# A change to a kernel

A Trainium2 kernel in raw Bass. Each change is traced through the code before it is run; then its result is given, and at the end why.

## The inputs

From the reference program:

~~~python
D_MODEL = 1024
BATCH = 1
SEQ = 512
DEPTH = 1
HEAD_DIM = 64
GRID_W = 64
NA_HEADS = 8
NA_WIN_ROWS = 8
NA_WIN_COLS = 16
NA_QCOL_BLOCK = 16
NA_KCOL_BLOCK = NA_QCOL_BLOCK + NA_WIN_COLS
DIL_CONFIGS = ((128, 1), (512, 4), (2048, 16))
DIL_HEADS_PER_GROUP = 4
DIL_N_GROUPS = len(DIL_CONFIGS)
DIL_QBLOCK = 64
ROT_DIM = HEAD_DIM // 4
ROPE_THETA = 500000.0
NA_WIDTH = NA_HEADS * HEAD_DIM
DIL_WIDTH = DIL_N_GROUPS * DIL_HEADS_PER_GROUP * HEAD_DIM
DIL_OUT_WIDTH = DIL_HEADS_PER_GROUP * HEAD_DIM
IN_WIDTH = 3 * NA_WIDTH + 3 * DIL_WIDTH + 2 * D_MODEL
PEER_HEADS = 8
PEER_NKEYS = 128
PEER_NEXPERTS = PEER_NKEYS * PEER_NKEYS
PEER_QDIM = 256
PEER_TOPK = 16
PEER_CHUNK = 256
PLE_DIM = 256
RMS_EPS = 1e-6
DEPTH_2 = 2
CHUNK = 64
N_EVEN = (DEPTH_2 + 1) // 2
N_ODD = DEPTH_2 // 2
DIFF_HEADS = 4
DIFF_HEAD_DIM = 64
DIFF_V_DIM = 2 * DIFF_HEAD_DIM
DIFF_WIDTH = DIFF_HEADS * DIFF_V_DIM
Q_BLOCK = 128
POOL_WINDOWS = (2, 4, 8, 16)
POOL_GROUPS = len(POOL_WINDOWS)
def setup_inputs(seed=0):
    out = dict(first_inputs(seed))
    for name, value in second_inputs(seed + 1).items():
        if name != "x":
            out[name + "_2"] = value
    return out
def setup_inputs(seed=0):
    import zlib
    import numpy as np
    out = dict(_drawn_inputs(seed))
    spreads = {}
    factors = {'qk_norm_dil': 2.931,
     'norm_ple': 3.419,
     'norm_final_2': 8.08,
     'ab_lambda_2': 3.387,
     'ab_subln_2': 5.201,
     'gla_b_gk_2': 3.288,
     'gla_norm_2': 27.522,
     'norm_ffn_2': 3.887}
    for name, (base, spread) in spreads.items():
        noise = np.random.default_rng([zlib.crc32(name.encode()), seed]).standard_normal(out[name].shape)
        drawn = base * np.exp(spread * noise) if base else spread * noise
        out[name] = jnp.asarray(drawn.astype(out[name].dtype))
    for name, factor in factors.items():
        out[name] = (out[name] * factor).astype(out[name].dtype)
    return out
~~~

## The kernel

This version passes the check below. Parts that the changes do not touch are left out, as marked.

~~~python
from contextlib import ExitStack
import concourse.bass as bass
from concourse import mybir
import numpy as np
F32 = mybir.dt.float32
F32R = mybir.dt.float32r
U32 = mybir.dt.uint32
I32 = mybir.dt.int32
ACT = mybir.ActivationFunctionType
ALU = mybir.AluOpType
AX = mybir.AxisListType
P = 128
T = 512
D = 1024
DC = D // P
# ... lines 16 to 18 left out
RING = 4
# ... lines 20 to 27 left out
DIL0, DIFF0 = 16, 32
# ... lines 29 to 45 left out
T_PLE = T_V + 128
T_AB = T_PLE + 10
T_ABO = T_AB + 16
# ... lines 49 to 63 left out
H_CAT = 40
# ... lines 65 to 84 left out
M_ID, M_D, M_256, M_128, M_64, M_ROT = range(6)
# ... lines 86 to 94 left out
def cat_chunk(n):
    return n // 2 + 4 * (n % 2)
# ... lines 97 to 151 left out
def program(nc, a, out, gates):
    with ExitStack() as ctx:
        sems = {}
        def S(name):
            if name not in sems:
                sems[name] = ctx.enter_context(nc.semaphore(name))
            return sems[name]
# ... lines 159 to 165 left out
        hS = sb("hS", [P, 2, DC, T], F32R)
        ring_at = nc.sbuf_base
        ring = sb("ring", [P, RING, DC, P])
        rhigh = sb("rhigh", [P, RING, DC, P], F32R)
# ... lines 170 to 177 left out
        pb = ctx.enter_context(nc.psum_tensor("pb", [P, 8, 512], F32))
        rlow = over(ring_at, 0, [P, RING, DC, P], F32R)
        def mat(n):
            return mats[:, n, :]
        def col(c):
            return small[:, c:c + 1]
        class Area:
            def __init__(self, at=0):
                self.at = at
            def take(self, *dims, dt=F32):
                size = int(np.prod(dims))
                if dt is F32R:
                    v = over(arena_at, self.at, [P, *dims], dt)
                    self.at += size
                    return v[tuple(slice(None) for _ in range(len(dims) + 1))]
                v = arena[:, self.at:self.at + size]
                self.at += size
                assert self.at <= ARENA, self.at
                if dt is not F32:
                    v = v.bitcast(dt)
                if len(dims) == 1:
                    return v
                names = "abcd"[:len(dims)]
                left = " ".join(names)
                return v.rearrange(f"p ({left}) -> p {left}", **dict(zip(names[1:], dims[1:])))
# ... lines 203 to 218 left out
        hu = [Area(at).take(DC, T, dt=F32R) for at in (at_blk, at_bias)]
        dil12 = A.take(256)
        at_work = A.at
        ropet = A.take(2, T)
        A.at = at_work
# ... lines 224 to 229 stand in the diff
        mt = B.take(2, 2, T)
        acts = nc.dram_tensor("acts", (NK, P, T), F32, kind="Internal").ap()
        actS = Area().take(2, 2, 8, T, dt=F32R)
        ga = Area(2 * 2 * 8 * T).take(2, T)
# ... lines 234 to 266 left out
        F = Area()
        dq = F.take(4, T)
        dk = F.take(4, T)
        dv = F.take(4, T)
        du = F.take(4, T)
        dot = F.take(4, T)
# ... lines 273 to 279 stand in the diff
        lam = F.take(8)
        lamp = F.take(2, HD)
        G = Area()
        lq = G.take(GH, T)
# ... lines 284 to 309 left out
        def _(sp):
# ... lines 311 to 313 left out
            def tile(n, src):
                if n >= RING:
                    sp.wait_ge(S("tile_done"), n - RING + 1)
                sp.dma_start(ring[:, n % RING, :, :], src).then_inc(S(f"w{n % RING}"), 16)
# ... lines 318 to 336 left out
            sp.wait_ge(S("at_max"), 4)
            sp.dma_start(nabias[:, 0, :, :], a["rpb"][2]).then_inc(S("bias2_in"), 16)
            sp.wait_ge(S("at_max"), 16)
# ... lines 340 to 375 left out
            def out_tile(g, j, r):
                n = T_V + 16 * j + r
                sp.wait_ge(S("tile_done"), g * 16 + (n - RING + 1))
                src = a["ev"][bass.ds(g * 16 + (16 * j + r // 8 * 8), 8), :, r % 8, :]
                sp.dma_start(ring[:, n % RING, :, :], src.rearrange("k p o -> p k o"))\
                    .then_inc(S(f"w{n % RING}"), 16)
# ... lines 382 to 407 left out
            sp.dma_start(poolc, a["c_pool"].partition_broadcast(P)).then_inc(S("pool_in"), 16)
            sp.dma_start(poolw, a["poolw"]).then_inc(S("pool_in"), 16)
            sp.dma_start(diffm, a["c_diff"]).then_inc(S("diff_in"), 16)
            tiles(T_AB + 8, T_AB + 24, W_AB + 8)
# ... lines 412 to 429 left out
        def _(gp):
            def split(s, n, g=0, step=0):
                gp.wait_ge(S("w_high"), g * step + rounded(n))
                gp.tensor_tensor(rlow[:, s, :, :], ring[:, s, :, :], rhigh[:, s, :, :].bitcast(F32),
                                 ALU.subtract).then_inc(S("w_split"), 1)
            def splits(n0, n1):
                turns = (n1 - n0) // RING
                if turns > 1:
                    with gp.Fori(0, turns) as g:
                        for n in range(n0, n0 + RING):
                            split(n % RING, n, g, RING)
                    n0 += turns * RING
                for n in range(n0, n1):
                    split(n % RING, n)
            def keep(n):
                gp.wait_ge(S(f"w{n % RING}"), 16 * (n // RING + 1))
                gp.wait_ge(S("w_split"), n)
                gp.sem_inc(S("w_split"), 1)
            splits(0, T_GATE)
            for o in range(DC):
                splits(T_GATE + 3 * o, T_GATE + 3 * o + 2)
                keep(T_GATE + 3 * o + 2)
            splits(T_OUT, T_QUERY)
            splits(T_QUERY, T_PLE)
# ... lines 454 to 464 stand in the diff
                    d2 = ptmp[:, lvl % 2, :]
                    gp.tensor_copy(d2[:, 0:w], src[:, 0:w])
                    gp.tensor_tensor(d2[:, w:T], src[:, w:T], src[:, 0:T - w], ALU.add).then_inc(S("pool_a"), 1)
                    n += 1
                    gp.wait_ge(S("pool_a"), n)
                    src = d2
                gp.tensor_tensor(src, src, poolc[:, gi, :], ALU.mult).then_inc(S("pool_b"), 1)
# ... lines 472 to 477 stand in the diff
        def _(pe):
            mm = pe.matmul
            def three(dst, a_high, a_low, b_high, b_low, start, stop):
                mm(dst, a_high, b_high, start=start, stop=False)
                mm(dst, a_high, b_low, start=False, stop=False)
                return mm(dst, a_low, b_high, start=False, stop=stop)
            def slot(n):
                pe.wait_ge(S("w_split"), n + 1)
                return n % RING
            def norm(k):
                if k == 3:
                    pe.wait_ge(S("x_upd"), X_PLE)
                for c in range(DC):
                    pe.wait_ge(S("sq_done"), 8 * k + c + 1)
                    mm(pb[:, MS_BANK[k], :], mat(M_D), sq[:, c % 2, :], start=c == 0, stop=c == DC - 1)\
                        .then_inc(S("sq_used"), 1)
            def linear(n, bank, h=hS, hwait=None, chunks=range(DC)):
                w = slot(n)
                for i, c in enumerate(chunks):
                    if hwait is not None:
                        pe.wait_ge(S("h_done"), hwait + i + 1)
                    m = three(pb[:, bank, :], rhigh[:, w, c, :], rlow[:, w, c, :], h[:, 0, c, :], h[:, 1, c, :],
                              i == 0, i == DC - 1)
                m.then_inc(S("tile_done"), 1)
            def by_token(dst, n, tokens, h=(hS[:, 0, :, :], hS[:, 1, :, :])):
                slot(n)
                slot(n + 1)
                s0 = n % RING
                dst = dst.rearrange("p (s o) -> p s o", o=P)
                for c in range(DC):
                    m = three(dst, h[0][:, c, tokens], h[1][:, c, tokens], rhigh[:, s0:s0 + 2, c, :],
                              rlow[:, s0:s0 + 2, c, :], c == 0, c == DC - 1)
# ... lines 510 to 514 left out
            for i in range(22):
                if i < 20:
                    if i >= 3:
                        pe.wait_ge(S("qk_normed"), max(i - 3, 1))
                    linear(T_QKNA + i, QK_BANK[i % 4], hwait=0 if i == 0 else None)
                if 1 <= i <= 20:
# ... lines 521 to 523 left out
                    mm(pb[:, 2 + (i - 1) % 2, :], mat(M_64), sq[:, (i - 1) % 2, :], start=True, stop=True)\
                        .then_inc(S("qk_ms"), 1)
                if i >= 10:
# ... lines 527 to 530 left out
                    mm(pb[:, 4 + r % 2, :], mat(M_ROT), qkd[:, r, :], start=True, stop=True)\
                        .then_inc(S("rope_rot"), 1)
            for k, tile0 in enumerate((T_VD12, T_VD12 + 2, T_VA, T_VA + 2, T_VD0)):
                for t in range(TT):
# ... lines 535 to 539 left out
                        pe.wait_ge(S("v_copied"), n - 1)
                    if k < 2:
                        m = by_token(pb[:, 6 + n % 2, 0:2 * P], tile0, tokens_of(t), hu)
                    else:
                        m = by_token(pb[:, 6 + n % 2, 0:2 * P], tile0, tokens_of(t))
# ... lines 545 to 559 stand in the diff
                            pe.wait_ge(S("at_out"), s0 + i - 3)
                        outp(i - 2).then_inc(S("at_pv"), 1)
            pe.wait_ge(S("v_copied"), 5 * TT)
            pe.wait_ge(S("rope_done"), 12)
            def na_scores(s):
                j, c = divmod(s, 4)
                for e in range(2):
                    k = qkna[e * HD:(e + 1) * HD, 4 + c, :].rearrange("p (r w) -> p r w", w=GW)
                    m = mm(pb[:, (s % 2) * 2 + e, 0:256].rearrange("p (l k) -> p l k", k=NB_WIN),
                           qkna[e * HD:(e + 1) * HD, c, j * P:(j + 1) * P],
                           k[:, :, NA_START[j]:NA_START[j] + NB_WIN], start=True, stop=True)
                return m
            def na_turn(s):
                if s >= 2:
# ... lines 574 to 580 stand in the diff
                if s == 0:
                    pe.wait_ge(S("va_regrouped"), 16 * 32)
                for e in range(2):
                    for half in range(2):
                        h = 2 * c + e
                        m = mm(pb[e * HD:(e + 1) * HD, 6 + s % 2, 0:P],
# ... lines 587 to 590 left out
            attention(16, 0, na_scores, na_turn, na_out)
            pe.wait_ge(S("at_out"), 16)
            def dil_scores(s):
                u, h = divmod(s, 4)
                e = slice((h % 2) * HD, (h % 2 + 1) * HD)
                c = h // 2
                mm(pb[:, (s % 2) * 2, :], qkd[e, c, u:T:4], qkd[e, 6 + c, :], start=True, stop=True)
                for g in (1, 2):
                    m = mm(pb[:, (s % 2) * 2 + 1, (g - 1) * P:g * P], qkd[e, 2 * g + c, u:T:4],
                           qkd[e, 6 + 2 * g + c, u:T:4], start=True, stop=True)
                return m
            def dil_turn(s):
                if s >= 1:
                    pe.wait_ge(S("at_pt"), DIL0 + s)
                for b in range(6):
                    m = pe.transpose(pb[:, 4 + b // 4, (b % 4) * P:(b % 4 + 1) * P],
                                     sc1[:, s % 2, b * P:(b + 1) * P], mat(M_ID))
                return m
            def dil_out(s):
                u, h = divmod(s, 4)
                dst = pb[(h % 2) * HD:(h % 2 + 1) * HD, 6 + s % 2, 0:P]
                for b in range(6):
# ... lines 613 to 616 left out
                    m = mm(dst, v, pt1[:, s % 2, b * P:(b + 1) * P], start=b == 0, stop=b == 5)
                return m
            attention(16, DIL0, dil_scores, dil_turn, dil_out)
            pe.wait_ge(S("at_out"), DIL0 + 16)
            for o in range(DC):
# ... lines 622 to 624 left out
                linear(T_GATE + 3 * o, b0)
                linear(T_GATE + 3 * o + 1, b0 + 1)
                w = slot(T_GATE + 3 * o + 2)
# ... lines 628 to 631 left out
                m.then_inc(S("tile_done"), 1)
            pe.wait_ge(S("h_raw"), H_MIX + 7)
            for o in range(DC):
                if o >= 4:
                    pe.wait_ge(S("x_upd"), o - 3)
                linear(T_OUT + o, o % 4, h=mS, hwait=H_MIX if o == 0 else None)
# ... lines 638 to 658 left out
            def up(n, e, g=0, step=0):
# ... lines 660 to 665 left out
                m.then_inc(S("tile_done"), 1)
            def down(n, e, x, half, g=0, step=0):
# ... lines 668 to 675 left out
                m.then_inc(S("tile_done"), 1)
# ... lines 677 to 680 left out
            for n in range(3):
                for t in range(TT):
                    src = (choice[:, n, t, :] if n < 2 else
                           score[:, t, :, :].rearrange("p h k -> p (h k)"))
                    m = pe.transpose(pb[:, 4 + n, t * P:(t + 1) * P], src, mat(M_ID))
# ... lines 686 to 689 left out
            for t in range(T):
# ... lines 691 to 695 left out
                mm(pb[:, 4 + (t // 4) % 4, (t % 4) * P:(t % 4 + 1) * P], oh2[:, t // 8 % 2, t % 8, :],
# ... lines 697 to 707 left out
            for half in range(2):
                w = slot(T_PLE + 5 * half)
                if half:
                    pe.wait_ge(S("x_upd"), X_PEER + 4)
                for o in range(4):
                    if half == 0 and o == 3:
                        pe.wait_ge(S("std_done"), 3)
                    for c in range(2):
                        m = mm(pb[:, o, :], ring[:, w, o * 2 + c, :], pT[:, c, :], start=c == 0, stop=c == 1)
                m.then_inc(S("tile_done"), 1)
                for o in range(4):
                    if half == 1:
                        pe.wait_ge(S("e_sig"), o + 1)
                    linear(T_PLE + 5 * half + 1 + o, 4 + o, hwait=H_NORM[2] if half == 0 and o == 0 else None)
            norm(3)
            for i in range(8):
                if i >= 4:
                    pe.wait_ge(S("d_copied"), i - 3)
                linear(T_AB + i, i % 4, hwait=H_NORM[3] if i == 0 else None)
            for n in range(2 * TT):
                if n >= 4:
                    pe.wait_ge(S("d_copied"), 8 + n - 3)
                by_token(pb[:, 4 + n % 4, 0:2 * P], T_AB + 8 + 2 * (n // TT), tokens_of(n % TT))\
                    .then_inc(S("dv_done"), 1)
# ... lines 732 to 741 stand in the diff
                    m = mm(pb[:, (s % 2) * 2 + e, 0:(i + 1) * P], dq[e * HD:(e + 1) * HD, h, i * P:(i + 1) * P],
                           dk[e * HD:(e + 1) * HD, h, 0:(i + 1) * P], start=True, stop=True)
                return m
            def diff_turn(s):
                i, h = divmod(s, 4)
# ... lines 747 to 762 stand in the diff
                    pe.wait_ge(S("h_raw"), H_CAT + 2 * h - 2)
                pe.wait_ge(S("do_sq"), h + 1)
                mm(pb[:, h % 2, :], mat(M_128), sq[:, h % 2, :], start=True, stop=True).then_inc(S("do_ms"), 1)
                pe.wait_ge(S("pooled"), h + 1)
                mm(pb[:, 2 + h % 2, :], poolw[:, h, :], du[:, h, :], start=True, stop=True)\
                    .then_inc(S("pool_mm"), 1)
            for o in range(DC):
                if o >= 4:
                    pe.wait_ge(S("x_upd"), X_PLE + o - 3)
                linear(T_ABO + o, 4 + o % 4, hwait=H_CAT if o == 0 else None,
                       chunks=[cat_chunk(n) for n in range(DC)])
# ... lines 774 to 783 left out
            for i in range(8):
                if i >= 4:
                    pe.wait_ge(S("l_copied"), i - 3)
                linear(T_GLA + i, i % 4, hwait=H_NORM[5] if i == 0 else None)
            pe.wait_ge(S("gkw_split"), 1)
            for c in range(DC):
                m = three(pb[0:16, 4, :], gkwh[:, c, :], gkwl[:, c, :], hS[:, 0, c, :], hS[:, 1, c, :],
                          c == 0, c == DC - 1)
            m.then_inc(S("gk_low"), 1)
            for n in range(4 * TT):
# ... lines 794 to 797 left out
                if n % TT == TT - 1:
                    pe.wait_ge(S("lv_done"), n + 1)
                    pe.sem_inc(S("tile_done"), 2)
            pe.wait_ge(S("gkl_copied"), 1)
            pe.wait_ge(S("l_copied"), 8)
            for h in range(GH):
                m = mm(pb[:, h, :], gku[0:16, h * P:(h + 1) * P], gkl[0:16, :], start=True, stop=True)
# ... lines 805 to 866 left out
            for o in range(DC):
                if o >= 4:
                    pe.wait_ge(S("x_upd"), X_F0 + o - 3)
                linear(T_GLO + o, o % 4, hwait=H_LO if o == 0 else None)
# ... lines 871 to 873 left out
        def _(sc):
            eps = col(C_EPS)
            def high(n, dst, src):
                sc.wait_ge(S("h_raw"), n + 1)
                sc.activation(dst, src, ACT.Copy).then_inc(S("h_high"), 1)
            made = [0]
            def parts(n):
                for m in range(made[0], n + 1):
                    if m not in WHOLE:
                        part(m % RING, 16 * (m // RING + 1))
                made[0] = max(made[0], n + 1)
            def part(s, count):
                sc.wait_ge(S(f"w{s}"), count)
                sc.activation(rhigh[:, s, :, :], ring[:, s, :, :], ACT.Copy).then_inc(S("w_high"), 1)
            def norm(k, x_before):
# ... lines 889 to 901 left out
                if k < 7:
                    parts([0, T_QUERY, T_PLE, T_AB, T_F0, T_GLA, T_F1][k] + 2)
                    for c in range(DC):
                        high(H_NORM[k] + c, hS[:, 0, c, :], sq[:, c % 2, :])
            norm(0, 0)
            for i in range(21):
                if i < 20:
                    parts(T_QKNA + i + 3)
                    sc.wait_ge(S("tile_done"), T_QKNA + i + 1)
# ... lines 911 to 924 left out
                if 2 <= i < 18:
                    e, c = divmod(i - 2, DC)
                    if i == 2:
                        sc.wait_ge(S("h_done"), 8)
                    sc.activation(hu[e][:, c, :].rearrange("p (u m) -> p u m", u=4),
                                  hS[:, e, c, :].bitcast(F32).rearrange("p (m u) -> p u m", u=4), ACT.Copy)\
                        .then_inc(S("h_by_u"), 1)
            for n in range(5 * TT):
                if n % TT == 0:
                    parts(T_VD12 + 2 * (n // TT) + 3)
                sc.wait_ge(S("v_done"), n + 1)
                t, h = n % TT, n // TT % 2 * 2 * P
                dst = (vd12[:, t, h:h + 2 * P] if n < 2 * TT else va[:, t, h:h + 2 * P] if n < 4 * TT
# ... lines 938 to 944 stand in the diff
                        exp(i).then_inc(S("at_exp"), 1)
                    if i >= 1:
                        sc.wait_ge(S("at_turned"), s0 + i)
# ... lines 948 to 956 stand in the diff
            attention(16, 0, na_exp,
                      lambda s: sc.activation(pt1[:, s % 2, 0:512], pb[:, 4 + s % 2, :], ACT.Copy))
            def dil_exp(s):
                v = sc1[:, s % 2, :]
                return sc.activation(v, v, ACT.Exp, bias=st1[:, s % 2, 3:4], accum_out=st1[:, s % 2, 4:5])
            def dil_pt(s):
                src = pb[:, 4:6, :].rearrange("p b n -> p (b n)")[:, 0:768]
                return sc.activation(pt1[:, s % 2, :], src, ACT.Copy)
            attention(16, DIL0, dil_exp, dil_pt)
            for o in range(DC + 1):
                if o < DC:
                    for e in range(2):
                        parts(T_GATE + 3 * o + e + 3)
                        sc.wait_ge(S("tile_done"), T_GATE + 3 * o + e + 1)
# ... lines 971 to 974 left out
                if o >= 1:
                    high(H_MIX + o - 1, mS[:, 0, o - 1, :], sq[:, (o - 1) % 2, :])
            for o in range(DC):
                parts(T_OUT + o + 3)
            norm(1, X_MIX)
            for i in range(PH + 1):
                if i < PH:
                    for half in range(2):
                        parts(T_QUERY + 2 * i + half + 3)
                        sc.wait_ge(S("tile_done"), T_QUERY + 2 * i + half + 1)
                        if i >= 2:
                            sc.wait_ge(S("s_done"), i - 1)
                        sc.activation(qh[:, i % 2, half, :], pb[:, (0, 6)[i % 2] + half, :], ACT.Copy)\
                            .then_inc(S("q_copied"), 1)
                if i >= 1:
# ... lines 990 to 992 left out
                    sc.activation(ssb[:, s, :, :].rearrange("p a b -> p (a b)"),
                                  pb[:, b0:b0 + 2, :].rearrange("p b n -> p (b n)"), ACT.Copy)\
                        .then_inc(S("s_copied"), 1)
            def gelu(k):
                parts(T_U + k + 3)
                sc.wait_ge(S("tile_done"), T_U + k + 1)
# ... lines 999 to 1001 left out
            def act_high(e, half, k, g=0, step=0):
                sc.wait_ge(S("e_raw"), g * step + (e + 1))
                sc.activation(actS[:, half, 0, k, :], std[:, k % 2, :], ACT.Copy).then_inc(S("e_high"), 1)
# ... lines 1005 to 1011 left out
            for n in range(3):
                sc.wait_ge(S("ch_turned"), n + 1)
                sc.activation(chT[:, n, :], pb[:, 4 + n, :], ACT.Copy).then_inc(S("ch_copied"), 1)
            for k in range(U_TOP - 2, U_TOP):
                gelu(k)
            for q in range(T // 4):
# ... lines 1018 to 1023 left out
                sc.activation(gbuf[:, b % 2, :, t0:t0 + 4], src, ACT.Copy).then_inc(S("gb_copied"), 1)
# ... lines 1025 to 1032 left out
            with sc.Fori(0, 7) as g:
                for r in range(16):
                    if r % 8 == 0:
                        sc.wait_ge(S("tile_done"), g * 16 + (T_V + r))
                    act_high(8 + r, (r // 8 + 1) % 2, r % 8, g, 16)
                    m = T_V + r + 3
                    part(m % RING, g * 64 + 16 * (m // RING + 1))
            made[0] = T_V + 115
            for r in range(112, NK):
                if r < 120:
                    if r == 112:
                        sc.wait_ge(S("tile_done"), T_V + r)
                    act_high(8 + r, 1, r % 8)
                parts(T_V + r + 3)
            def hidden(t0, e0, func):
                for i, (kind, j) in enumerate(ffn_tiles()):
                    parts(min(t0 + i + 3, T_END - 1))
# ... lines 1050 to 1052 left out
                    sc.wait_ge(S("tile_done"), t0 + i + 1)
# ... lines 1054 to 1061 left out
            for o in range(DC):
                parts(T_PLE + 4 + o + (o >= 4))
                sc.wait_ge(S("tile_done"), T_PLE + 2 + o + (o >= 4))
# ... lines 1065 to 1068 left out
            for i in range(8):
                parts(T_AB + i + 3)
                sc.wait_ge(S("tile_done"), T_AB + i + 1)
                dst = dq[:, i, :] if i < 4 else dk[:, i - 4, :]
                sc.activation(dst, pb[:, i % 4, :], ACT.Copy, scale=0.125 if i < 4 else 1.0)\
                    .then_inc(S("d_copied"), 1)
            for n in range(2 * TT):
                if n % TT == 0:
                    parts(T_AB + 8 + 2 * (n // TT) + 3)
                sc.wait_ge(S("dv_done"), n + 1)
# ... lines 1079 to 1101 stand in the diff
                    sc.wait_ge(S("do_ms"), h - 1)
                sc.activation(sq[:, h % 2, :], dot[:, h, :], ACT.Square).then_inc(S("do_sq"), 1)
                sc.wait_ge(S("do_ms"), h + 1)
                if h >= 2:
                    sc.wait_ge(S("do_rstd"), h - 1)
# ... lines 1107 to 1113 stand in the diff
                hidden(t0, 128 + 32 * layer, ACT.Relu)
            ffn(4, 0, T_F0, X_AB)
            norm(5, X_F0)
            for i in range(8):
                parts(T_GLA + i + 3)
                sc.wait_ge(S("tile_done"), T_GLA + i + 1)
                dst2 = lq[:, i, :] if i < 4 else lk[:, i - 4, :]
                sc.activation(dst2, pb[:, i % 4, :], ACT.Copy, scale=float(P ** -0.5) if i < 4 else 1.0)\
                    .then_inc(S("l_copied"), 1)
            sc.wait_ge(S("gk_low"), 1)
            sc.activation(gkl[0:16, :], pb[0:16, 4, :], ACT.Copy).then_inc(S("gkl_copied"), 1)
            for n in range(4 * TT):
                if n % TT == 0:
                    parts(T_GLA + 8 + 2 * (n // TT) + 3)
                sc.wait_ge(S("lv_done"), n + 1)
                h = n // TT * 2 * P
                sc.activation(lv[:, n % TT, h:h + 2 * P], pb[:, 6 + n % 2, 0:2 * P], ACT.Copy)\
# ... lines 1131 to 1139 left out
            for i in range(8):
                parts(T_GLA + 16 + i + 3)
                sc.wait_ge(S("tile_done"), T_GLA + 16 + i + 1)
                sc.activation(lg[:, i, :], pb[:, 6 + i % 2, :], ACT.Silu).then_inc(S("lg_copied"), 1)
            parts(T_GLO + 3)
# ... lines 1145 to 1149 left out
            sc.activation(lkt.rearrange("p t h k -> p (t h k)"),
                          pb[:, 0:4, :].rearrange("p b n -> p (b n)"), ACT.Copy).then_inc(S("lkt_copied"), 1)
# ... lines 1152 to 1182 left out
        def _(ve):
            def norm(k):
# ... lines 1185 to 1187 left out
                if k == 7:
                    for c in range(DC):
                        ve.scalar_tensor_tensor(xT[:, c, :], xT[:, c, :], col(C_GAIN + 8 * k + c), rstd[:, 0, :],
                                                ALU.mult, ALU.mult).then_inc(S("final_done"), 1)
                    return
                split(H_NORM[k],
                      lambda c, to: ve.scalar_tensor_tensor(to, xT[:, c, :], col(C_GAIN + 8 * k + c),
                                                            rstd[:, 0, :], ALU.mult, ALU.mult),
                      sq, lambda c: c, hS)
            def split(h0, write, tmp, chunk, dst):
                for c in range(DC + 1):
                    if c < DC:
                        if c >= 2:
                            ve.wait_ge(S("h_done"), h0 + c - 1)
                        write(c, tmp[:, c % 2, :]).then_inc(S("h_raw"), 1)
                    if c >= 1:
                        ve.wait_ge(S("h_high"), h0 + c)
                        ve.tensor_tensor(dst[:, 1, chunk(c - 1), :], tmp[:, (c - 1) % 2, :],
                                         dst[:, 0, chunk(c - 1), :].bitcast(F32), ALU.subtract).then_inc(S("h_done"), 1)
            norm(0)
            ve.wait_ge(S("rope_in"), 16)
            for i in range(22):
                if i < 20:
# ... lines 1211 to 1218 left out
                    if i < 4:
                        raw, rs = (v.rearrange("p (r j w) -> p r j w", j=NA_BLOCKS, w=NB_COLS) for v in (raw, rs))
                        for j in range(NA_BLOCKS):
                            m = ve.scalar_tensor_tensor(
                                dst1[:, j * P:(j + 1) * P].rearrange("p (r w) -> p r w", w=NB_COLS),
                                raw[:, :, j, :], col(gain), rs[:, :, j, :], ALU.mult, ALU.mult)
                    else:
                        m = ve.scalar_tensor_tensor(dst1, raw, col(gain), rs, ALU.mult, ALU.mult)
                    m.then_inc(S("qk_normed"), 1)
                if i >= 10:
# ... lines 1229 to 1232 left out
                    ve.tensor_tensor(ropet[:, r % 2, :], pb[:, 4 + r % 2, :], rope[:, 1, :], ALU.mult)\
                        .then_inc(S("rope_sin"), 1)
                    ve.tensor_tensor(qkd[:, r, :], qkd[:, r, :], rope[:, 0, :], ALU.mult)\
                        .then_inc(S("rope_cos"), 1)
                    ve.wait_ge(S("rope_sin"), r + 1)
# ... lines 1238 to 1256 stand in the diff
                                                stat[:, s % 2, e:e + 1])
                m.then_inc(S("at_max"), 1)
                ve.wait_ge(S("at_max"), s0 + s + 1)
                if joint:
                    ve.tensor_tensor(stat[:, s % 2, 2:3], stat[:, s % 2, 0:1], stat[:, s % 2, 1:2], ALU.max)\
                        .then_inc(S("dil_max2"), 1)
                    ve.wait_ge(S("dil_max2"), s + 1)
                    ve.tensor_scalar(stat[:, s % 2, 3:4], stat[:, s % 2, 2:3], -1.0, None, ALU.mult)\
                        .then_inc(S("at_neg"), 1)
                else:
                    ve.tensor_scalar(stat[:, s % 2, 2:4], stat[:, s % 2, 0:2], -1.0, None, ALU.mult)\
                        .then_inc(S("at_neg"), 1)
            def na_max(s):
                j, c = divmod(s, 4)
                if s == 0:
                    ve.wait_ge(S("rope_done"), 12)
# ... lines 1273 to 1285 stand in the diff
                j, c = divmod(s, 4)
                if s == 0:
# ... lines 1288 to 1294 stand in the diff
                    ve.wait_ge(S("dil_in"), 32)
                    ve.wait_ge(S("at_turned"), 16)
                smax_of(DIL0, s, [(sc1[:, s % 2, 0:512], pb[:, (s % 2) * 2, :], dil0[:, u, :]),
                                   (sc1[:, s % 2, 512:768], pb[:, (s % 2) * 2 + 1, 0:256], dil12)],
                        st1, joint=True)
            def dil_prob(s):
                ve.reciprocal(st1[:, s % 2, 6:7], st1[:, s % 2, 4:5]).then_inc(S("at_rsum"), 1)
                ve.wait_ge(S("at_rsum"), DIL0 + s + 1)
                v = sc1[:, s % 2, :]
                return ve.tensor_scalar(v, v, st1[:, s % 2, 6:7], None, ALU.mult)
            def dil_outp(s):
# ... lines 1306 to 1312 stand in the diff
                ve.wait_ge(S("tile_done"), T_GATE + 3 * o + 3)
                ve.wait_ge(S("sig_done"), 2 * o + 2)
                ve.tensor_tensor(mt[:, o % 2, :, :], pb[:, b0 + 2:b0 + 4, :], sig[:, o % 2, :, :], ALU.mult)\
                    .then_inc(S("gated"), 1)
                ve.wait_ge(S("gated"), o + 1)
                return ve.tensor_tensor(to, mt[:, o % 2, 0, :], mt[:, o % 2, 1, :], ALU.add)
            split(H_MIX, merge, sq, lambda c: c, mS)
            def add_x(c, bank):
                return ve.tensor_tensor(xT[:, c, :], pb[:, bank, :], xT[:, c, :], ALU.add)\
                    .then_inc(S("x_upd"), 1)
            for o in range(DC):
                ve.wait_ge(S("tile_done"), T_OUT + o + 1)
# ... lines 1325 to 1327 left out
            for i in range(PH):
# ... lines 1329 to 1348 left out
                ve.tensor_tensor(cand.rearrange("p t (a b) -> p t a b", b=16),
                                 top[:, 0:4, :].unsqueeze(3).to_broadcast([P, 4, 16, 16]),
                                 top[:, 4:8, :].unsqueeze(2).to_broadcast([P, 4, 16, 16]), ALU.add)\
# ... lines 1352 to 1392 left out
                for e in range(2):
                    ve.tensor_reduce(choice[:, e, :, i * 16:(i + 1) * 16],
                                     oneh[:, e, :, :].rearrange("p (t k) j -> p t k j", k=16),
                                     AX.X, ALU.add).then_inc(S("sel_done"), 1)
# ... lines 1397 to 1415 left out
            for t in range(T):
# ... lines 1417 to 1422 left out
                ve.tensor_scalar(oh1[:, t % 8, :], iota, chT[:, 0, t:t + 1], chT[:, 2, t:t + 1],
                                 ALU.is_equal, ALU.mult).then_inc(S("oh_done"), 1)
# ... lines 1425 to 1428 left out
            def gated(e, g=0):
# ... lines 1430 to 1433 left out
                ve.tensor_tensor(std[:, e % 2, :], va_in[:, e % 4, :], gtile[:, e % 4, :], ALU.mult)\
                    .then_inc(S("e_raw"), 1)
            def add_down(n, x, g=0, step=0):
                ve.wait_ge(S("tile_done"), g * step + (n + 1))
# ... lines 1438 to 1458 left out
            for o in range(DC):
                ve.wait_ge(S("e_sig"), o + 1)
                ve.tensor_tensor(et[:, o % 2, :], pb[:, o % 4, :], esig[:, o % 2, :], ALU.mult)\
                    .then_inc(S("e_mul"), 1)
                ve.wait_ge(S("e_mul"), o + 1)
                ve.tensor_tensor(xT[:, o, :], xT[:, o, :], et[:, o % 2, :], ALU.add).then_inc(S("x_upd"), 1)
            ve.wait_ge(S("x_upd"), X_PLE)
            norm(3)
            for e in range(2):
                l0 = C_LAM + 2 * e * HD
                m = ve.tensor_tensor_reduce(lamp[:, e, :], small[:, l0:l0 + HD], small[:, l0 + HD:l0 + 2 * HD],
                                            1.0, 0.0, ALU.mult, ALU.add, lam[:, e:e + 1])
            m.then_inc(S("lam_dot"), 1)
            ve.wait_ge(S("lam_exp"), 1)
            ve.tensor_tensor(lam[:, 4:5], lam[:, 3:4], lam[:, 2:3], ALU.subtract).then_inc(S("lam_a"), 1)
            ve.wait_ge(S("lam_a"), 1)
            ve.tensor_scalar(lam[:, 5:6], lam[:, 4:5], -LAM_INIT, None, ALU.add).then_inc(S("lam_b"), 1)
            ve.wait_ge(S("lam_b"), 1)
            def diff_max(s):
# ... lines 1478 to 1499 stand in the diff
                    ve.wait_ge(S("do_std"), h + 1)
                    ve.reciprocal(rstd[:, h % 2, :], std[:, h % 2, :]).then_inc(S("do_rstd"), 1)
                    ve.wait_ge(S("do_rstd"), h + 1)
                    if h == 0:
                        ve.wait_ge(S("at_out"), DIFF0 + 16)
                    return ve.scalar_tensor_tensor(to, dot[:, h, :], col(C_SUBLN), rstd[:, h % 2, :],
# ... lines 1506 to 1513 stand in the diff
            def ffn(k, layer, t0, x0):
                ve.wait_ge(S("x_upd"), x0)
                norm(k)
                for i, (kind, j) in enumerate(ffn_tiles()):
# ... lines 1518 to 1523 left out
                    ve.tensor_tensor(std[:, j % 2, :], ga[:, j % 2, :], ga[:, j % 2, :], ALU.mult)\
# ... lines 1525 to 1538 left out
            for h in range(GH):
                m = ve.tensor_scalar(la[:, h, :], pb[:, h, :], col(C_BGK + h), 0.0, ALU.add, ALU.min)
# ... lines 1541 to 1546 left out
            ve.tensor_scalar(laf, laf, 1.0 / 16, None, ALU.mult).then_inc(S("la_c"), 1)
            ve.wait_ge(S("la_c"), 1)
            for h in range(GH):
                m = ve.tensor_tensor_scan(lb[:, h, :], scan, la[:, h, :], 0.0, ALU.mult, ALU.add)
# ... lines 1551 to 1563 left out
            ve.tensor_tensor(lks[:, 0, :], lks[:, 0, :], lkf, ALU.mult).then_inc(S("lkd_done"), 1)
# ... lines 1565 to 1600 left out
            ve.tensor_tensor(lqs[:, 0, :], lqs[:, 0, :], lqf, ALU.mult).then_inc(S("lqe_done"), 1)
# ... lines 1602 to 1613 left out
            def gated_heads(n, to):
# ... lines 1615 to 1619 left out
                ve.scalar_tensor_tensor(loT[:, n, :], loT[:, n, :], col(C_GLAN + n), rstd[:, h % 2, :],
                                        ALU.mult, ALU.mult).then_inc(S("lo_normed"), 1)
# ... lines 1622 to 1624 left out
            for o in range(DC):
                ve.wait_ge(S("tile_done"), T_GLO + o + 1)
# ... lines 1627 to 1701 left out
~~~

## The check

Each version is built for the chip and then run in the instruction-level simulator with its race detector on. The run must end, and the outputs must be finite and agree with the reference within bounds. A version can fail by a data race, a semaphore race, a deadlock, NaN or inf, wrong values, a read of memory that it has not written, or a refusal by the build. The simulator fills memory that was never written with NaN and refuses most reads of bytes that still belong to an earlier tile. The race detector takes semaphore waits and drains, with what follows from them, as order. Queue order serves between TensorE's matmuls and transposes, except in the row-tile case below; on another engine it does not order a compute instruction's write after an earlier compute instruction's read, whatever the distance. It also counts as data races, when nothing orders them, two engines on one PSUM bank and 32-partition quadrant, reads included; two matmuls from different row tiles of one tiling mode into one bank and quadrant; and two Pool instructions in which different Q7 cores both read or both write the same 16 partitions, the cores being counted from each operand's start partition. A wait on an engine's compute instruction covers its earlier compute instructions. Most reads of SBUF or PSUM bytes last written under another tensor's name are refused, padding included.

## Change 1, to the kernel above

~~~diff
--- before.py
+++ after.py
@@ -224,6 +224,7 @@
         sc1 = A.take(2, 768)
         pt1 = A.take(2, 768)
         st1 = A.take(2, 8)
+        sc1n = sc1.rearrange("p a b -> p (a b)").rearrange("p (a b) -> p a b", a=3)
         mS = Area(0).take(2, DC, T, dt=F32R)
         B = Area(2 * DC * T)
         sig = B.take(2, 2, T)
@@ -273,7 +274,7 @@
         poolc = F.take(4, T)
         poolw = F.take(4, P)
         diffm = F.take(T)
-        dsc = F.take(2, 2, T)
+        dsc = F.take(3, 2, T)
         dpt = F.take(2, T)
         st2 = F.take(2, 8)
         ptmp = F.take(2, T)
@@ -454,11 +455,11 @@
             for half in range(2):
                 keep(T_PLE + 5 * half)
                 splits(T_PLE + 5 * half + 1, T_PLE + 5 * half + 5)
-            splits(T_AB, T_ABO + RING)
+            splits(T_AB, T_ABO)
             gp.wait_ge(S("pool_in"), 32)
-            gp.wait_ge(S("d_copied"), 20)
             n = 0
             for gi in range(4):
+                gp.wait_ge(S("d_copied"), 16 + gi + 1)
                 src = du[:, gi, :]
                 for lvl in range(gi + 1):
                     w = 1 << lvl
@@ -472,6 +473,7 @@
                 gp.wait_ge(S("pool_b"), gi + 1)
                 gp.tensor_tensor(du[:, gi, :], src, du[:, gi, :], ALU.subtract).then_inc(S("pooled"), 1)
                 gp.wait_ge(S("pooled"), gi + 1)
+                splits(T_ABO + gi, T_ABO + gi + 1)
             splits(T_ABO + RING, T_F0)
             splits(T_F0, T_END)
         @block.tensor
@@ -545,15 +547,18 @@
                     m.then_inc(S("v_done"), 1)
                 pe.wait_ge(S("v_done"), TT * (k + 1))
                 pe.sem_inc(S("tile_done"), 2)
-            def attention(n, s0, scores, turn, outp):
+            def attention(n, s0, scores, turn, outp, beside=None):
+                scores(0).then_inc(S("at_scores"), 1)
                 for i in range(n + 2):
-                    if i < n:
-                        if i >= 2:
-                            pe.wait_ge(S("at_max"), s0 + i - 1)
-                        scores(i).then_inc(S("at_scores"), 1)
+                    if i + 1 < n:
+                        if i >= 1:
+                            pe.wait_ge(S("at_max"), s0 + i)
+                        scores(i + 1).then_inc(S("at_scores"), 1)
                     if 1 <= i <= n:
                         pe.wait_ge(S("at_prob"), s0 + i)
                         turn(i - 1).then_inc(S("at_turned"), 1)
+                    if beside is not None and i < n:
+                        beside(i)
                     if i >= 2:
                         pe.wait_ge(S("at_pt"), s0 + i - 1)
                         if i >= 4:
@@ -574,7 +579,7 @@
                     pe.wait_ge(S("at_pt"), s - 1)
                 for b in range(4):
                     m = pe.transpose(pb[:, 4 + s % 2, b * P:(b + 1) * P],
-                                     sc1[:, s % 2, b * P:(b + 1) * P], mat(M_ID))
+                                     sc1n[:, s % 3, b * P:(b + 1) * P], mat(M_ID))
                 return m
             def na_out(s):
                 j, c = divmod(s, 4)
@@ -732,10 +737,19 @@
                 if n % TT == TT - 1:
                     pe.wait_ge(S("dv_done"), n + 1)
                     pe.sem_inc(S("tile_done"), 2)
-            for i in range(4):
-                pe.wait_ge(S("d_copied"), 4 + i + 1)
-                linear(T_AB + 12 + i, i)
-            pe.wait_ge(S("d_copied"), 20)
+            pe.wait_ge(S("d_copied"), 16)
+            def pool_in(i):
+                j, r = divmod(i, 4)
+                n = T_AB + 12 + j
+                if r == 0:
+                    slot(n)
+                    if j >= 1:
+                        pe.wait_ge(S("d_copied"), 16 + j)
+                for c in range(2 * r, 2 * r + 2):
+                    m = three(pb[:, 7, :], rhigh[:, n % RING, c, :], rlow[:, n % RING, c, :], hS[:, 0, c, :],
+                              hS[:, 1, c, :], c == 0, c == DC - 1)
+                if r == 3:
+                    m.then_inc(S("tile_done"), 1)
             def diff_scores(s):
                 i, h = divmod(s, 4)
                 for e in range(2):
@@ -747,16 +761,18 @@
                 if s >= 2:
                     pe.wait_ge(S("at_pt"), DIFF0 + s - 1)
                 for b in range(i + 1):
-                    m = pe.transpose(pb[:, 4 + s % 2, b * P:(b + 1) * P], dsc[:, s % 2, 0, b * P:(b + 1) * P],
+                    m = pe.transpose(pb[:, 4 + s % 2, b * P:(b + 1) * P], dsc[:, s % 3, 0, b * P:(b + 1) * P],
                                      mat(M_ID))
                 return m
             def diff_out(s):
                 i, h = divmod(s, 4)
+                if s >= 1:
+                    pe.wait_ge(S("at_out"), DIFF0 + s)
                 for b in range(i + 1):
-                    m = mm(pb[:, 6 + s % 2, 0:P], dv[:, b, h * P:(h + 1) * P], dpt[:, s % 2, b * P:(b + 1) * P],
+                    m = mm(pb[:, 6, 0:P], dv[:, b, h * P:(h + 1) * P], dpt[:, s % 2, b * P:(b + 1) * P],
                            start=b == 0, stop=b == i)
                 return m
-            attention(16, DIFF0, diff_scores, diff_turn, diff_out)
+            attention(16, DIFF0, diff_scores, diff_turn, diff_out, pool_in)
             for h in range(4):
                 if h >= 2:
                     pe.wait_ge(S("do_std"), h - 1)
@@ -938,7 +954,7 @@
                        else vd0[:, t, :])
                 sc.activation(dst, pb[:, 6 + n % 2, 0:2 * P], ACT.Copy).then_inc(S("v_copied"), 1)
             parts(T_GATE + 3)
-            def attention(n, s0, exp, pt):
+            def attention(n, s0, exp, pt, beside=None):
                 for i in range(n + 1):
                     if i < n:
                         sc.wait_ge(S("at_neg"), s0 + i + 1)
@@ -948,9 +964,11 @@
                         if i >= 3:
                             sc.wait_ge(S("at_pv"), s0 + i - 2)
                         pt(i - 1).then_inc(S("at_pt"), 1)
+                    if beside is not None:
+                        beside(i)
             def na_exp(s):
                 for e in range(2):
-                    v = sc1[:, s % 2, e * 256:(e + 1) * 256]
+                    v = sc1n[:, s % 3, e * 256:(e + 1) * 256]
                     m = sc.activation(v, v, ACT.Exp, bias=st1[:, s % 2, 2 + e:3 + e],
                                       accum_out=st1[:, s % 2, 4 + e:5 + e])
                 return m
@@ -1079,23 +1097,27 @@
                 h = n // TT * 2 * P
                 sc.activation(dv[:, n % TT, h:h + 2 * P], pb[:, 4 + n % 4, 0:2 * P], ACT.Copy)\
                     .then_inc(S("d_copied"), 1)
-            for i in range(4):
-                parts(T_AB + 12 + i + 3)
-                sc.wait_ge(S("tile_done"), T_AB + 12 + i + 1)
-                sc.activation(du[:, i, :], pb[:, i, :], ACT.Copy).then_inc(S("d_copied"), 1)
+            parts(T_AB + 15)
             sc.wait_ge(S("lam_dot"), 1)
             sc.activation(lam[:, 2:4], lam[:, 0:2], ACT.Exp).then_inc(S("lam_exp"), 1)
-            parts(T_ABO + 3)
+            def pool_in(i):
+                if i >= 6 and i % 4 == 2:
+                    parts(T_ABO + i // 4 - 1)
+                if i >= 4 and i % 4 == 0:
+                    j = i // 4 - 1
+                    sc.wait_ge(S("tile_done"), T_AB + 12 + j + 1)
+                    sc.activation(du[:, j, :], pb[:, 7, :], ACT.Copy).then_inc(S("d_copied"), 1)
             def diff_exp(s):
                 w = (s // 4 + 1) * P
                 for e in range(2):
-                    v = dsc[:, s % 2, e, 0:w]
+                    v = dsc[:, s % 3, e, 0:w]
                     m = sc.activation(v, v, ACT.Exp, bias=st2[:, s % 2, 2 + e:3 + e],
                                       accum_out=st2[:, s % 2, 4 + e:5 + e])
                 return m
             attention(16, DIFF0, diff_exp,
                       lambda s: sc.activation(dpt[:, s % 2, 0:(s // 4 + 1) * P],
-                                              pb[:, 4 + s % 2, 0:(s // 4 + 1) * P], ACT.Copy))
+                                              pb[:, 4 + s % 2, 0:(s // 4 + 1) * P], ACT.Copy), pool_in)
+            parts(T_ABO + 3)
             sc.wait_ge(S("at_out"), DIFF0 + 16)
             for h in range(4):
                 if h >= 2:
@@ -1107,7 +1129,7 @@
                 sc.activation(std[:, h % 2, :], pb[:, h % 2, :], ACT.Sqrt, bias=col(C_EPS + 2),
                               scale=1.0 / (1.0 - LAM_INIT) ** 2).then_inc(S("do_std"), 1)
                 for n in ((), (0, 1), (2, 3), (4, 5, 6, 7))[h]:
-                    high(H_CAT + n, hS[:, 0, cat_chunk(n), :], ptmp[:, n % 2, :])
+                    high(H_CAT + n, hS[:, 0, cat_chunk(n), :], dsc[:, 0, n % 2, :])
             parts(T_F0 + 2)
             def ffn(k, layer, t0, x0):
                 norm(k, x0)
@@ -1238,19 +1260,19 @@
                     ve.wait_ge(S("rope_cos"), r + 1)
                     ve.tensor_tensor(qkd[:, r, :], qkd[:, r, :], ropet[:, r % 2, :], ALU.add)\
                         .then_inc(S("rope_done"), 1)
-            def attention(n, s0, smax, norm_p, outp):
-                for i in range(n + 2):
+            def attention(n, s0, buffers, smax, norm_p, outp):
+                for i in range(n + 3):
+                    if i < n:
+                        ve.wait_ge(S("at_scores"), s0 + i + 1)
+                        if i >= buffers:
+                            ve.wait_ge(S("at_turned"), s0 + i - buffers + 1)
+                        smax(i)
                     if 1 <= i <= n:
                         ve.wait_ge(S("at_exp"), s0 + i)
                         norm_p(i - 1).then_inc(S("at_prob"), 1)
-                    if i < n:
-                        ve.wait_ge(S("at_scores"), s0 + i + 1)
-                        if i >= 2:
-                            ve.wait_ge(S("at_turned"), s0 + i - 1)
-                        smax(i)
-                    if i >= 2:
-                        ve.wait_ge(S("at_pv"), s0 + i - 1)
-                        outp(i - 2).then_inc(S("at_out"), 1)
+                    if i >= 3:
+                        ve.wait_ge(S("at_pv"), s0 + i - 2)
+                        outp(i - 3).then_inc(S("at_out"), 1)
             def smax_of(s0, s, parts, stat, joint=False):
                 for e, (dst, src, mask) in enumerate(parts):
                     m = ve.tensor_tensor_reduce(dst, src, mask, 1.0, -3e38, ALU.add, ALU.max,
@@ -1273,13 +1295,13 @@
                     ve.wait_ge(S("bias_in"), 16)
                 if s == 12:
                     ve.wait_ge(S("bias2_in"), 16)
-                smax_of(0, s, [(sc1[:, s % 2, e * 256:(e + 1) * 256], pb[:, (s % 2) * 2 + e, 0:256],
+                smax_of(0, s, [(sc1n[:, s % 3, e * 256:(e + 1) * 256], pb[:, (s % 2) * 2 + e, 0:256],
                                    nabias[:, NA_SLOT[j], 2 * c + e, :]) for e in range(2)], st1)
             def na_prob(s):
                 ve.reciprocal(st1[:, s % 2, 6:8], st1[:, s % 2, 4:6]).then_inc(S("at_rsum"), 1)
                 ve.wait_ge(S("at_rsum"), s + 1)
                 for e in range(2):
-                    v = sc1[:, s % 2, e * 256:(e + 1) * 256]
+                    v = sc1n[:, s % 3, e * 256:(e + 1) * 256]
                     m = ve.tensor_scalar(v, v, st1[:, s % 2, 6 + e:7 + e], None, ALU.mult)
                 return m
             def na_outp(s):
@@ -1288,7 +1310,7 @@
                     ve.wait_ge(S("va_regrouped"), 16 * 32)
                 dst = naT[:, c, :].rearrange("p (r w) -> p r w", w=GW)[:, :, j * NB_COLS:(j + 1) * NB_COLS]
                 return ve.tensor_copy(dst, pb[:, 6 + s % 2, 0:P].rearrange("p (r w) -> p r w", w=NB_COLS))
-            attention(16, 0, na_max, na_prob, na_outp)
+            attention(16, 0, 3, na_max, na_prob, na_outp)
             def dil_max(s):
                 u, h = divmod(s, 4)
                 if s == 0:
@@ -1306,7 +1328,7 @@
                 u, h = divmod(s, 4)
                 e = slice((h % 2) * HD, (h % 2 + 1) * HD)
                 return ve.tensor_copy(dilT[e, h // 2, u:T:4], pb[e, 6 + s % 2, 0:P])
-            attention(16, DIL0, dil_max, dil_prob, dil_outp)
+            attention(16, DIL0, 2, dil_max, dil_prob, dil_outp)
             ve.wait_ge(S("at_out"), DIL0 + 16)
             def merge(o, to):
                 b0 = (o % 2) * 4
@@ -1478,22 +1500,21 @@
                 w = (s // 4 + 1) * P
                 if s == 0:
                     ve.wait_ge(S("diff_in"), 16)
-                smax_of(DIFF0, s, [(dsc[:, s % 2, e, 0:w], pb[:, (s % 2) * 2 + e, 0:w], diffm[:, T - w:T])
+                smax_of(DIFF0, s, [(dsc[:, s % 3, e, 0:w], pb[:, (s % 2) * 2 + e, 0:w], diffm[:, T - w:T])
                                     for e in range(2)], st2)
             def diff_prob(s):
                 w = (s // 4 + 1) * P
                 ve.reciprocal(st2[:, s % 2, 6:8], st2[:, s % 2, 4:6]).then_inc(S("at_rsum"), 1)
                 ve.wait_ge(S("at_rsum"), DIFF0 + s + 1)
-                v1, v2 = dsc[:, s % 2, 0, 0:w], dsc[:, s % 2, 1, 0:w]
-                ve.tensor_scalar(v1, v1, st2[:, s % 2, 6:7], None, ALU.mult)
-                ve.tensor_scalar(v2, v2, st2[:, s % 2, 7:8], lam[:, 5:6], ALU.mult, ALU.mult)\
-                    .then_inc(S("diff_both"), 1)
+                v1, v2 = dsc[:, s % 3, 0, 0:w], dsc[:, s % 3, 1, 0:w]
+                ve.tensor_scalar(st2[:, s % 2, 5:6], st2[:, s % 2, 7:8], lam[:, 5:6], None, ALU.mult)
+                ve.tensor_scalar(v1, v1, st2[:, s % 2, 6:7], None, ALU.mult).then_inc(S("diff_both"), 1)
                 ve.wait_ge(S("diff_both"), s + 1)
-                return ve.tensor_tensor(v1, v1, v2, ALU.add)
+                return ve.scalar_tensor_tensor(v1, v2, st2[:, s % 2, 5:6], v1, ALU.mult, ALU.add)
             def diff_outp(s):
                 i, h = divmod(s, 4)
-                return ve.tensor_copy(dot[:, h, i * P:(i + 1) * P], pb[:, 6 + s % 2, 0:P])
-            attention(16, DIFF0, diff_max, diff_prob, diff_outp)
+                return ve.tensor_copy(dot[:, h, i * P:(i + 1) * P], pb[:, 6, 0:P])
+            attention(16, DIFF0, 3, diff_max, diff_prob, diff_outp)
             def cat(n, to):
                 h = n // 2
                 if n % 2 == 0:
@@ -1506,8 +1527,7 @@
                                                    ALU.mult, ALU.mult)
                 ve.wait_ge(S("pool_mm"), h + 1)
                 return ve.tensor_scalar(to, pb[:, 2 + h % 2, :], col(C_POOL + h), None, ALU.mult)
-            ve.wait_ge(S("pooled"), 4)
-            split(H_CAT, cat, ptmp, cat_chunk, hS)
+            split(H_CAT, cat, dsc[:, 0, :, :], cat_chunk, hS)
             for o in range(DC):
                 ve.wait_ge(S("tile_done"), T_ABO + o + 1)
                 add_x(o, 4 + o % 4)
~~~

### Trace

1. Hunks in order.
- `sc1n` views `sc1` (2x768) as 3x512.
- `dsc` grows from 2 to 3 slots, so `dpt`, `st2`, `ptmp`, `lam`, `lamp` move.
- Pool waits `d_copied` per group and interleaves the T_ABO splits.
- PE attention issues scores one turn ahead and takes `beside`. NA turns read `sc1n`.
- The pooling linears move into the diff attention on bank 7, in quarters. `diff_out` keeps to bank 6 with an `at_out` wait.
- ACT attention gets `beside`, which copies bank 7 to `du` and runs `parts`.
- `high` for H_CAT reads `dsc[:, 0]`.
- VE attention is reordered, with `buffers` and `outp` at lag 3.
- `diff_prob` uses `st2[5:6]` and a fused multiply-add.
- The `pooled` 4 wait before cat goes, and cat's temporary becomes `dsc[:, 0, :, :]`.

2. Space and views. `sc1` holds 1536 contiguous floats per partition, so 3x512 fits exactly. F: five 2048s give 10240, poolc 12288, poolw 12800, diffm 13312, dsc 16384, dpt 17408, st2 17424, ptmp 18448, lam 18456, lamp 18584. ARENA is not printed. `ga` already ends at 17408, and the attention area must hold qkna, qkd, the v tiles, the biases and the score buffers, which by their index ranges come to more than 20000 floats. Growth is 4 KiB and nothing printed contradicts it. The moved buffers are each written in this phase before being read.

3. Can the look-ahead overwrite scores? Banks are `(s % 2) * 2 + e`. PE: scores(0); trip 0 scores(1), untouched banks; trip 1 waits `at_max` s0+1 and then scores(2) overwrites banks 0-1, which smax(0) has read. Trip 14 waits s0+14 and issues scores(15), reusing scores(13)'s banks. `at_max` rises once per smax on its last reduce. Closed by `pe.wait_ge(S("at_max"), s0 + i)`.

4. Is there a cycle? VE trip i needs scores(i), issued in PE trip i-1, then `at_turned` s0+i-buffers+1. With 3 buffers at i=3 that is turn(0), PE trip 1, which needs prob(0) from VE trip 1. With 2 buffers at i=2 it is again turn(0) in PE trip 1, behind scores(2) whose `at_max` 1 came in VE trip 0. VE trip i's `at_pv` s0+i-2 is output i-3, PE trip i-1. PE trip i needs prob(i-1) from VE trip i, and in diff `at_out` DIFF0+i-2, which is outp(i-3), also VE trip i. ACT pt(i-2) comes in its trip i-1. Every edge goes back or stays in the trip, with VE needing only earlier PE trips. VE trip 18 does outp(15), so `at_out` reaches 16.

5. Score slots. smax(3) overwrites slot 0 after `at_turned` s0+1, and turn(0) waited for prob(0); this also covers VE's own read of `v2` in the e=1 half. Passing to dilated, `sc1` slot 0 covers sc1n slot 0 and half of slot 1. `ve.wait_ge(S("at_turned"), 16)` covers the last NA transposes.

6. Statistics stay at `s % 2` while smax(s+2) now runs before prob(s+1). smax(2) writes 0:4 of slot 0. exp(0) read 2:4, and VE waited `at_exp` s0+1 in trip 1 before prob(0), so the read is over; the same wait carries `at_neg` 1, which covers the negation's read of 0:2. exp(2) writes 4:6 after `at_neg` 3, behind prob(0) on VE.

7. Is `st2[5:6]` overwritten while the sum is needed? The reciprocal reads 4:6 and `ve.wait_ge(S("at_rsum"), DIFF0 + s + 1)` precedes the write. The Trainium skill's VectorE page says the pipeline drain does not make a same-engine read-after-write safe, so the scalar's later read needs a wait. `diff_both` is raised by the following VE instruction, and its wait covers the earlier one. That wait also covers `v1`. exp(s+2) overwrites 5:6 only after `at_neg` s+3, issued after prob(s). The operands follow the order used in norm: v2 * scalar + v1. The result equals the old one up to rounding, and `lam_b` orders lam.

8. Bank 7. dv used banks 4-7 and `pe.wait_ge(S("d_copied"), 16)` covers all their reads. pool_in(0) starts group j=0, and PE trip 3 raises tile_done to T_AB+13. ACT trip 4 waits for that and copies to du[0], d_copied 17. PE pool_in(4) waits 16+1 = 17. ACT trip 4 first needs turn(3), issued in PE trip 4 before `beside(4)`, and `at_pv` s0+2 from PE trip 3, so there is no cycle. Last: pool_in(15) ends group 3 and ACT trip 16 copies j=3, d_copied 20. Accumulation starts at c=0 and stops at c=7 with nobody else in bank 7; attention uses 0-3, 4-5 and 6. By the skill's PSUM page the `first_mm` clear reaches only that bank, so interleaved groups elsewhere are not disturbed.

9. Ring. T_AB+12..15 need tile_done up to T_AB+12, reached after dq, dk and dv, so `parts(T_AB + 15)` ends before attention. Pool splits T_AB..T_ABO-1 (16 tiles, four turns) without waiting on pooling. T_ABO+0 loads after T_AB+13, PE trip 3; ACT takes it in trip 6. T_ABO+1 loads after T_AB+14, PE trip 7, taken in trip 10; T_ABO+2 loads after trip 11, taken in trip 14; T_ABO+3 after attention. Pool's split after group gi then gets `w_high`. Nothing in the attention waits on those splits, so Pool stalling there blocks nobody. Counts remain in order.

10. Bank 6 alone: diff_out(s) waits `at_out` DIFF0+s, hence outp(s-1) has read. dpt slot: pt(i-1) waits `at_pv` s0+i-2, covering output i-3. NA and dilated keep banks 6+s%2, with PE's `at_out` s0+i-3 covering the output two back.

11. Does cat overwrite `hS` or `dsc` too early? s=15 uses slot 0 of dsc, the very slot cat takes. cat's first write waits `at_out` DIFF0+16, behind outp(15), behind `at_pv`, behind turn(15) and pool_in(15). ACT waits `at_out` too before `high`. The names match: `dsc[:, 0, n % 2, :]` is what split writes at `c % 2`.

12. The removed `pooled` 4 wait kept VE off `ptmp` while Pool worked there; cat no longer touches `ptmp`. PE still waits `pooled` h+1 before each pool matmul, and VE waits `pool_mm`. T_ABO linears use bank 7 again at o=3; by then PE has waited pooled 4, hence d_copied 20. Banks 0-3 of cat follow `at_out` 16 through `do_sq`.

13. Later owners: actS covers 0..16384 and so the third dsc slot, and ga covers dpt. The FFN starts behind `x_upd` of T_ABO, which follows `h_done` of all cat chunks. pool_in's `du` is read by Pool after `d_copied` 17+gi. Row tiles: e halves write separate banks, and a bank's reuse waits `at_max`.

14. No fault follows from the printed lines. The riskiest new access is the bank 7 accumulation spread through the attention, closed by `d_copied` 16+j and `tile_done`; next is cat's reuse of dsc slot 0, closed by `at_out` DIFF0+16. The residue is the unprinted ARENA. The forecast is a pass.

Verdict before the run: it passes the check (chance of passing: 85 in 100).

### Result

The version passed the check. It also gave the right result on a Trainium2 chip.

## Why change 1 passed

A near version failed with a data race:

~~~text
PsumBankConflict: PSUM bank conflict (core 0): PE WRITE(pb) and the earlier DVE READ(pb) both use PSUM bank 6, partitions 0-31, and nothing orders them: the earlier instruction is DVE instruction #2064 and engine PE is only synchronized with DVE instructions through #2063.
Prior Instruction I-22104 : DVE TensorCopy wait:S[at_pv]>=33 out=[dt.float32@s_arena_set+8192:[[28100, 128], [1, 128]]] in=[dt.float32@pb_set+3072:[[4096, 128], [1, 128]]]  update:S[at_out]++1
[cut]
~~~

From that version to this one:

~~~diff
--- before.py
+++ after.py
@@ -555,9 +555,9 @@
                             pe.wait_ge(S("at_max"), s0 + i)
                         scores(i + 1).then_inc(S("at_scores"), 1)
-                    if beside is not None and i < n:
-                        beside(i)
                     if 1 <= i <= n:
                         pe.wait_ge(S("at_prob"), s0 + i)
                         turn(i - 1).then_inc(S("at_turned"), 1)
+                    if beside is not None and i < n:
+                        beside(i)
                     if i >= 2:
                         pe.wait_ge(S("at_pt"), s0 + i - 1)
@@ -767,6 +767,8 @@
             def diff_out(s):
                 i, h = divmod(s, 4)
+                if s >= 1:
+                    pe.wait_ge(S("at_out"), DIFF0 + s)
                 for b in range(i + 1):
-                    m = mm(pb[:, 6, s % 2 * P:(s % 2 + 1) * P], dv[:, b, h * P:(h + 1) * P], dpt[:, s % 2, b * P:(b + 1) * P],
+                    m = mm(pb[:, 6, 0:P], dv[:, b, h * P:(h + 1) * P], dpt[:, s % 2, b * P:(b + 1) * P],
                            start=b == 0, stop=b == i)
                 return m
@@ -1512,5 +1514,5 @@
             def diff_outp(s):
                 i, h = divmod(s, 4)
-                return ve.tensor_copy(dot[:, h, i * P:(i + 1) * P], pb[:, 6, s % 2 * P:(s % 2 + 1) * P])
+                return ve.tensor_copy(dot[:, h, i * P:(i + 1) * P], pb[:, 6, 0:P])
             attention(16, DIFF0, 3, diff_max, diff_prob, diff_outp)
             def cat(n, to):
~~~

The riskiest place is bank 6, which every `diff_out` now shares while bank 7 holds the pooling sums. What keeps it right is `if s >= 1: pe.wait_ge(S("at_out"), DIFF0 + s)`: output s is not written until DVE has copied output s-1.

The near version lacked that wait and alternated between two 128-column slices of bank 6. Its message names a DVE copy waiting `at_pv>=33`, which is DIFF0+1, so `diff_outp(0)`, reading `pb` at 3072 = 6 x 512. The PE write is not named; likely it is `diff_out(1)`, issued in PE trip 3. There `if i >= 4` is false, and later `at_out` s0+i-3 only covers the output two back. PE knew DVE through #2063, likely prob(2), which VE trip 3 issues just before that copy, #2064.

The rule comes from the message and the check, and the PSUM page agrees: two engines collide per bank and 32-partition quadrant, disjoint columns included. So separate slices gave no protection. In the kernel before the change `pb[:, 6 + s % 2, 0:P]` put neighbouring outputs in different banks, and a wait two back was enough. The added wait closes no cycle: PE trip i needs `outp(i-3)`, whose `at_pv` comes from PE trip i-1.

The trace in hindsight. Step 10 decided it: "diff_out(s) waits `at_out` DIFF0+s, hence outp(s-1) has read", with step 4 showing that this wait closes no cycle. Recounted: `dsc` ends at 16384 and `lamp` at 18584; `at_out` reaches 16 in VE trip 18; group j=3 is copied in ACT trip 16.

Step 2 rested on the left-out ARENA and a rough sum of attention buffers. The near message prints an arena row of 28100 elements, above 18584, and the pass settles that doubt. Step 14 ranked bank 7 and `dsc` slot 0 as the riskiest accesses; the near run shows what a missing wait does at bank 6, and the other two without their waits are not run.

To carry over. When a change packs alternating matmul outputs into one PSUM bank, check that each write waits for the other engine's read of the immediately preceding output; disjoint columns of that bank and quadrant do not separate them.
